# A change to a kernel

A Trainium2 kernel in raw Bass. Each change is traced through the code before it is run; then its result is given, and at the end why.

## The inputs

From the reference program:

~~~python
D_MODEL = 1024
BATCH = 1
SEQ = 512
DEPTH = 1
DEC_BATCH = 8
DEC_SEQ = 16
PAST_LEN = 1024
CHUNK = 64
CONV_W = 4
LRU_WIDTH = 1024
LRU_HEADS = 8
LRU_BLOCK = LRU_WIDTH // LRU_HEADS
LRU_C = 8.0
D_INNER = 2 * D_MODEL
SSD_HEAD_DIM = 64
SSD_HEADS = D_INNER // SSD_HEAD_DIM
SSD_GROUPS = 4
HEADS_PER_GROUP = SSD_HEADS // SSD_GROUPS
D_STATE = 128
SSD_CONV_DIM = D_INNER + 2 * SSD_GROUPS * D_STATE
N_BRANCH = 2
FFN_DIM = 2816
EPS = 1e-6
IN_COLS = 2 * LRU_WIDTH + D_INNER + SSD_CONV_DIM + SSD_HEADS + N_BRANCH * D_MODEL
kernel_name = 'hybrid_rglru_ssd_macaron_stream_step'
~~~

The reference program's inputs, by name, type and shape:

~~~text
x_prompt: float32 [1, 512, 1024]
x_sample: float32 [8, 16, 1024]
state_lru_conv: float32 [1, 8, 3, 1024]
state_lru_h: float32 [1, 8, 1024]
state_ssd_conv: float32 [1, 8, 3, 3072]
state_ssd_h: float32 [1, 8, 32, 64, 128]
norm_ffn1_g: float32 [1, 1024]
ffn1_w_up: float32 [1, 1024, 5632]
ffn1_w_down: float32 [1, 2816, 1024]
norm_mix_g: float32 [1, 1024]
w_in: float32 [1, 1024, 9248]
b_gate: float32 [1, 2048]
lru_conv_w: float32 [1, 4, 1024]
lru_conv_b: float32 [1, 1024]
lru_w_rg: float32 [1, 8, 128, 128]
lru_b_rg: float32 [1, 1024]
lru_w_ig: float32 [1, 8, 128, 128]
lru_b_ig: float32 [1, 1024]
lru_lambda: float32 [1, 1024]
ssd_conv_w: float32 [1, 4, 3072]
ssd_conv_b: float32 [1, 3072]
ssd_dt_bias: float32 [1, 32]
ssd_A_log: float32 [1, 32]
ssd_D: float32 [1, 32]
ssd_norm_g: float32 [1, 2048]
w_br_lru: float32 [1, 1024, 1024]
w_br_ssd: float32 [1, 2048, 1024]
w_out: float32 [1, 1024, 1024]
norm_ffn2_g: float32 [1, 1024]
ffn2_w_up: float32 [1, 1024, 5632]
ffn2_w_down: float32 [1, 2816, 1024]
norm_final_g: float32 [1024]
~~~

## The kernel

This version passes the check below. Parts that the changes do not touch are left out, as marked.

~~~python
from contextlib import ExitStack
import concourse.bass as bass
from concourse import mybir
F32 = mybir.dt.float32
F32R = mybir.dt.float32r
ACT = mybir.ActivationFunctionType
ALU = mybir.AluOpType
P = 128
D_MODEL = 1024
SEQ, DEC_B, DEC_L = 512, 8, 16
TOK = SEQ + DEC_B * DEC_L
HALF = TOK // 2
KT = D_MODEL // P
NT = TOK // P
FFN = 2816
FFN_GROUPS = [8, 8, 6]
HEADS, HD, NS = 32, 64, 128
GROUPS, HPG = 4, 8
PAIRS = HPG // 2
D_INNER = 2048
CONV_TILES = KT + 24
COL_GATE, COL_Z, COL_XBC, COL_DT, COL_MIX = 1024, 2048, 4096, 7168, 7200
# ... lines 23 to 27 left out
TINY = 1e-30
GELU_C, GELU_A = 0.7978845608028654, 0.044715
UP_UNITS = [2 * n for n in FFN_GROUPS]
# ... lines 31 to 45 stand in the diff
U_FFN2, O_FFN2 = U_OUT + KT, O_OUT + KT
U_END, O_FIN = U_FFN2 + FFN_UNITS, O_FFN2 + FFN_UNITS
V_SCW, V_SCB, V_LCB = 0, 96, 120
# ... lines 49 to 51 left out
SQ_FFN1, SQ_MIX, SQ_GRP, SQ_FFN2 = 0, KT, 2 * KT, 2 * KT + GROUPS * SQG
XN_FFN1, XN_MIX, XN_GRP, XN_FFN2 = 0, KT, 2 * KT, 2 * KT + GROUPS * PAIRS
LV_P, LV_Q, LV_LA, LV_IX, LV_V, LV_U0, LV_AH, LV_U1, LV_A0, LV_SCAN, LV_Y = range(1, 12)
# ... lines 55 to 73 stand in the diff
    return buf[:, bass.ds(i, 1), :].rearrange("p o n -> p (o n)")
def halves(ap):
    return ap.rearrange("p (h c) -> p h c", h=2)
def sampled(ap):
    return ap.rearrange("p (b c) -> p b c", b=DEC_B)
def layer(nc, x_prompt, x_sample, state_lru_conv, state_lru_h, state_ssd_conv, state_ssd_h,
# ... lines 80 to 85 left out
    ctx = ExitStack()
    with ctx:
        def sb(stack, name, shape, dt=F32):
            return stack.enter_context(nc.sbuf_tensor(name, shape, dt))
        s = {n: ctx.enter_context(nc.semaphore(n)) for n in SEMAPHORES}
        resid = sb(ctx, "resid", [P, KT, TOK])
        act_hi = sb(ctx, "act_hi", [P, KT, TOK], F32R)
        act_lo = sb(ctx, "act_lo", [P, KT, TOK], F32R)
# ... lines 94 to 96 left out
        ident = sb(ctx, "ident", [P, P])
        ones = sb(ctx, "ones", [P, P])
        le_mask = sb(ctx, "le_mask", [P, 2, P])
# ... lines 100 to 106 stand in the diff
        tail = sb(ctx, "tail", [P, CONV_TILES, TAIL])
        h0_lru = sb(ctx, "h0_lru", [P, KT, DEC_B])
        h_tail = sb(ctx, "h_tail", [P, KT, 1 + DEC_B])
# ... lines 110 to 133 left out
        mix = ExitStack()
# ... lines 135 to 149 left out
        with ExitStack() as sc:
            dt_x, dt_e, dt_w, dt_l, dt_row, da_row, keep, e_row = (
                sb(sc, n, [HEADS, TOK]) for n in
                ("dt_x", "dt_e", "dt_w", "dt_l", "dt_row", "da_row", "keep", "e_row"))
            with ExitStack() as lru:
                w_gates = sb(lru, "w_gates", [P, 2, P])
                xc, t_r, t_i, l_a, l_t2, l_a2, l_u, g_2, g_q, g_t, h_seq = (
# ... lines 157 to 165 stand in the diff
            lmat = sb(sc, "lmat", [P, HPG, P])
            cbm = sb(sc, "cbm", [P, P])
            b_tok = sb(sc, "b_tok", [P, P])
# ... lines 169 to 177 stand in the diff
            with ExitStack() as dc:
                m_hi = sb(dc, "m_hi", [P, HPG, P], F32R)
                m_lo = sb(dc, "m_lo", [P, HPG, P], F32R)
# ... lines 181 to 186 left out
        pu = [ctx.enter_context(nc.psum_tensor(f"pu{i}", [P, 2, 512], F32)) for i in range(2)]
        pn = [ctx.enter_context(nc.psum_tensor(f"pn{i}", [P, 2, 512], F32)) for i in range(2)]
        x_spill = nc.dram_tensor("x_spill", [P, KT * TOK], F32, kind="Internal").ap()
        e_spill = nc.dram_tensor("e_spill", [HEADS, TOK], F32, kind="Internal").ap()
# ... lines 191 to 194 left out
        def out(o):
            return pu[o % 2][:, :, 0:HALF]
        FFNS = ((U_FFN1, O_FFN1, 0, ffn1_w_up[0], ffn1_w_down[0]),
                (U_FFN2, O_FFN2, 22, ffn2_w_up[0], ffn2_w_down[0]))
        W_IN = w_in[0]
# ... lines 200 to 208 left out
        def _(sp):
            def load(k, base, per, i, src, nk=KT, wide=False):
                side = (base + k) % 2
                if not (isinstance(i, int) and base + per * i + k < 2):
                    sp.wait_ge(s["w_lo_done"], per * i + (base + k - 1))
                dst = w_raw[:, side, 0:nk, :]
                if wide:
                    dst = w_raw[:, side, :, :].rearrange("p (k two) c -> p k (two c)", two=2)
                sp.dma_start(dst, src).then_inc(s[f"w_in{side}"], 16)
            def cols(w, c, k0=0, nk=KT, width=P):
                return w[k0 * P:(k0 + nk) * P, bass.ds(c, width)].rearrange("(k p) c -> p k c", p=P)
            def load_ffn(u, o, ci, w_up, w_down, first):
                tile0 = 0
                for gi, n, uu, _, _, ud, _ in ffn_plan(u, o, ci):
# ... lines 223 to 230 left out
                    with sp.Fori(0, KT // 2) as i:
                        for k in range(2):
                            load(k, ud, 2, i, cols(w_down, i * (2 * P) + k * P, tile0, n), n)
                    tile0 += n
            for t in range(NT):
# ... lines 236 to 246 stand in the diff
                for k in range(2):
                    load(4 + k, U_GRP, GRP_UNITS, g, cols(W_IN, g * P + (COL_XBC + D_INNER + k * 512)))
# ... lines 249 to 256 left out
            sp.wait_ge(s["gate_out"], GROUPS * 64)
# ... lines 258 to 268 left out
            for t in range(NT):
# ... lines 270 to 272 left out
                if t < NT - 1:
                    sp.wait_ge(s["y_dma"], 16 * (t + 1))
            sp.wait_ge(s["y_dma"], 16 * NT)
        @block.gpsimd
        def _(pool):
            steps = [0]
            def chain(ins):
                steps[0] += 1
                ins.then_inc(s["const"], 1)
                pool.wait_ge(s["const"], steps[0])
            chain(pool.memset(ident[:, :], 0.0))
            chain(pool.affine_select(out=ident[:, :], in_=ident[:, :], compare_op=ALU.not_equal, fill=1.0,
                                     base=0, pattern=[[-1, P]], channel_multiplier=1))
            chain(pool.memset(ones[:, :], 1.0))
# ... lines 287 to 293 stand in the diff
                chain(pool.affine_select(out=gt_mask[:, m, :], in_=gt_mask[:, m, :], compare_op=ALU.is_ge,
                                         fill=0.0, base=-1, pattern=[[-1, P]], channel_multiplier=1))
            for mask, inner in ((sampled(le_mask[:, 1, :]), [[0, DEC_L]]), (sampled(gt_mask[:, 1, :]), [[0, DEC_L]]),
                                (seq_mask[:, :], [])):
                chain(pool.affine_select(out=mask, in_=mask, compare_op=ALU.is_ge, fill=0.0, base=0,
# ... lines 299 to 309 stand in the diff
            pool.memset(acc_ssd[:, 1:KT, :], 0.0).then_inc(s["acc_zero"], 1)
            def history(n, c):
                pool.wait_ge(s["conv"], n * 7 + 1)
                dst = ext[:, EXT_P:EXT].rearrange("p (b c) -> p b c", b=DEC_B)[:, :, 0:HIST]
                src = tail[:, bass.ds(c, 1), HIST:TAIL].rearrange("p o (b w) -> p (o b) w", b=DEC_B)
                pool.tensor_copy(dst, src).then_inc(s["hist_in"], 1)
            def last_rows(n, c):
                pool.wait_ge(s["ext_in"], n * 3 + 3)
                dst = tail[:, bass.ds(c, 1), :].rearrange("p o w -> p (o w)")
                pool.tensor_copy(dst[:, 0:HIST], ext[:, SEQ:EXT_P]).then_inc(s["tail_in"], 1)
                src = ext[:, EXT_P:EXT].rearrange("p (b c) -> p b c", b=DEC_B)[:, :, DEC_L:DEC_L + HIST]
                pool.tensor_copy(dst[:, HIST:TAIL].rearrange("p (b w) -> p b w", b=DEC_B), src).then_inc(s["tail_in"], 1)
                pool.wait_ge(s["tail_in"], n * 2 + 2)
            def lru_front(j):
                pool.wait_ge(s["gates_mm"], j + 1)
                pool.dma_start(w_gates[:, 0, :], lru_w_rg[0, bass.ds(j, 1)].rearrange("o i j -> i (o j)")).then_inc(s["wg_in"], 16)
                pool.dma_start(w_gates[:, 1, :], lru_w_ig[0, bass.ds(j, 1)].rearrange("o i j -> i (o j)")).then_inc(s["wg_in"], 16)
                history(j, j)
                last_rows(j, j)
            def lru_tails(j):
                pool.wait_ge(s["lru_v"], j * LV + LV_SCAN)
                dst = h_tail[:, bass.ds(j, 1), :].rearrange("p o b -> p (o b)")
# ... lines 332 to 350 stand in the diff
                        pool.dma_start(h0[qq][:, a, :, :], h_src[bass.ds(g * PAIRS + (2 * qq + a), 1)].rearrange(
                            "o r b n -> r (o b) n")).then_inc(s[f"h0_in{qq}"], 16)
# ... lines 353 to 356 left out
                    history(n, c)
                    last_rows(n, c)
# ... lines 359 to 364 stand in the diff
                        if part is da_hr:
                            col = col.bitcast(F32)
                        pool.tensor_tensor(dst[:, :, :], col.unsqueeze(2).to_broadcast([P, HPG, P]), le,
                                           ALU.mult).then_inc(s["m_built"], 1)
# ... lines 369 to 376 stand in the diff
                pool.wait_ge(s["gate_out"], g * 64 + 48)
            pool.wait_ge(s["out_free"], O_TAIL)
# ... lines 379 to 386 left out
            pool.dma_start(g_fin[:, :], norm_final_g.rearrange("(o d) -> o d", o=1).to_broadcast([P, D_MODEL])).then_inc(s["gfin"], 16)
# ... lines 388 to 390 left out
        def _(pe):
# ... lines 392 to 405 left out
            def unit(ub, ob, per_u, per_o, i, hi, lo, nk=KT, ready=None):
                pe.wait_ge(s["w_lo_done"], i * per_u + (ub + 1))
                open_out(i * per_o + ob)
                products(out(ob), ub % 2, [(t, t) for t in range(nk)], hi, lo, ready)
# ... lines 410 to 415 left out
            def ffn(u, o, ci, sq0, xn0):
                norm_sum(sq0 + KT)
                cut = ("xh_done", "xl_done", xn0, 0)
                for gi, n, uu, ou, cc, ud, od in ffn_plan(u, o, ci):
                    with pe.Fori(0, n) as i:
                        for k in range(2):
                            unit(uu + k, ou + k, 2, 2, i, act_hi, act_lo,
                                 ready=cut if gi == 0 and k == 0 else None)
# ... lines 424 to 451 left out
            def lru_gates(j):
                pe.wait_ge(s["wg_in"], j * 32 + 32)
                pe.wait_ge(s["conv"], j * 7 + 8)
                for w in range(2):
                    for h in range(2):
# ... lines 457 to 476 stand in the diff
                          start=True, stop=True)
            pe.matmul(pn[1][:, 1, 0:(NT - 1) * HEADS], ones[:, :],
# ... lines 479 to 486 stand in the diff
                def sv(t, step):
                    pe.wait_ge(s["ssd_v"], g * SV_GRP + (SV * t + step))
                def scores(t):
                    tile = slice(t * P, (t + 1) * P)
                    if t == 0:
                        pe.wait_ge(s["xb_out"], g * 6 + 6)
                    else:
                        sv(t - 1, SV_T2)
                    for q in range(PAIRS):
                        ins = pe.transpose(pn[0][:, 0, q * P:(q + 1) * P], xf[:, q, tile], ident[:, :])
                    ins.then_inc(s["ssd_p"], 1)
                    pe.transpose(pn[0][:, 1, 0:P], xf[:, PAIRS, tile], ident[:, :])
# ... lines 499 to 509 stand in the diff
                            ins = pe.matmul(pn[1][:, b, :], gt_r[:, t // (NT - 1), :],
                                            m[:, 4 * b:4 * b + 4, :].rearrange("p h l -> p (h l)"),
                                            start=(part == 0), stop=(part == 1))
                    ins.then_inc(s["ssd_p"], 1)
                def inner(t):
                    sv(t, SV_G)
                    for h in range(HPG):
                        r = HD * (h % 2)
# ... lines 518 to 539 stand in the diff
                    if t < NT - 2:
                        grp_unit(UG_Z + t + 1)
# ... lines 542 to 544 left out
                    if t == 0:
                        pe.wait_ge(s["ht_zero"], g + 1)
# ... lines 547 to 550 left out
                    ins.then_inc(s["ssd_p"], 1)
# ... lines 552 to 566 left out
                def from_states(qq):
                    for a in range(2):
                        q = 2 * qq + a
                        pe.wait_ge(s["out_free"], g * GRP_OUTS + (O_GRP + OG_OLD[qq] + a + 1))
# ... lines 571 to 575 left out
                def new_states(qq):
                    for a in range(2):
                        o = O_GRP + OG_NEW[qq] + a
# ... lines 579 to 586 stand in the diff
                old_states(0)
                gate_unit(1)
# ... lines 589 to 591 left out
                pe.wait_ge(s["bseq"], g + 1)
                new_states(0)
                from_states(1).then_inc(s["ssd_p"], 1)
# ... lines 595 to 598 left out
                for r in range(4):
                    pe.wait_ge(s["w_lo_done"], g * GRP_UNITS + (U_GRP + UG_BR + r + 1))
                    for m in range(2):
                        o = O_GRP + OG_BR + 2 * r + m
                        open_out(g * GRP_OUTS + o)
                        products(out(o), (U_GRP + UG_BR + r) % 2, [(k, 2 * k + m) for k in range(PAIRS)], yn_hi, yn_lo,
                                 ready=("xh_done", "xl_done", g * PAIRS + XN_GRP, 0)
                                 if r == 0 and m == 0 else None)
            with pe.Fori(0, KT // 2) as i:
                for m in range(2):
                    unit(U_MRG + m, O_MRG + m, 2, 2, i, yl_hi, yl_lo,
                         ready=("yl_hi_done", "yl_lo_done", 0, 0) if m == 0 else None)
# ... lines 611 to 621 left out
            with pe.Fori(0, KT // 2) as i:
                for k in range(2):
                    unit(U_OUT + k, O_OUT + k, 2, 2, i, act_hi, act_lo,
                         ready=("mh_done", "ml_done", 0, 0) if k == 0 else None)
# ... lines 626 to 634 left out
        def _(act):
# ... lines 636 to 639 left out
            def take(u, o, per_u, per_o, i):
                act.wait_ge(s["out_ready"], i * per_o + (o + 1))
                cut_weights(u + 2, per_u, i)
# ... lines 643 to 658 left out
            def ffn(u, o, ci, n_norm, xn0, final):
# ... lines 660 to 663 left out
                for gi, n, uu, ou, cc, ud, od in ffn_plan(u, o, ci):
# ... lines 665 to 670 left out
                    last = final and gi == len(FFN_GROUPS) - 1
# ... lines 672 to 677 left out
            rows = [(ssd_conv_w[0].rearrange("w (k p) -> (w k) p", p=P), 0, 0),
# ... lines 679 to 684 left out
            for src, t, r in rows:
                act.dma_start(vec_rows[r:r + src.shape[0], t, :], src).then_inc(s["params"], 16)
            act.dma_start(hist_rows[:, 0:D_MODEL], state_lru_conv[0].rearrange("b w c -> (b w) c")).then_inc(s["params"], 16)
            act.dma_start(hist_rows[:, D_MODEL:], state_ssd_conv[0].rearrange("b w c -> (b w) c")).then_inc(s["params"], 16)
            act.dma_start(h0_rows[:, :], state_lru_h[0]).then_inc(s["params"], 16)
# ... lines 690 to 696 stand in the diff
            def lru_decay():
                lam = vec[:, V_LAM:V_LAM + KT]
# ... lines 699 to 710 left out
            def to_ext(o, per_o, i, n):
                act.wait_ge(s["hist_in"], n + 2)
                act.activation(ext[:, HIST:HIST + HALF], pu[o % 2][:, 0, 0:HALF], ACT.Copy).then_inc(s["ext_in"], 1)
                act.activation(ext[:, HIST + HALF:EXT_P], pu[o % 2][:, 1, 0:SEQ - HALF], ACT.Copy).then_inc(s["ext_in"], 1)
                act.activation(ext[:, EXT_P:EXT].rearrange("p (b c) -> p b c", b=DEC_B)[:, :, HIST:],
                               sampled(pu[o % 2][:, 1, SEQ - HALF:HALF]), ACT.Copy).then_inc(s["ext_in"], 1)
            def lru_front(j):
                take(U_LRU, O_LRU, 2, 2, j)
                to_ext(O_LRU, 2, j, j)
            def lru_head(j, last=False):
                def lv(step):
# ... lines 722 to 730 stand in the diff
                lv(LV_P)
                act.activation(halves(t_i[:, :]), pn[1][:, :, 0:HALF], ACT.Tanh, scale=0.5,
                               bias=v(j + V_BI)).then_inc(s["lru_a"], 1)
                lv(LV_Q)
                act.activation(g_t[:, :], g_q[:, :], ACT.Tanh, scale=GELU_C).then_inc(s["lru_a"], 1)
                lv(LV_LA)
                act.activation(l_a[:, :], t_r[:, :], ACT.Exp).then_inc(s["lru_a"], 1)
                act.activation(l_t2[:, :], t_r[:, :], ACT.Tanh).then_inc(s["lru_a"], 1)
                la(LA_A)
                act.activation(l_a2[:, :], l_a[:, :], ACT.Square).then_inc(s["lru_a"], 1)
                if not last:
# ... lines 742 to 750 stand in the diff
            act.wait_ge(s["dt_a"], 1)
            act.activation(dt_e[:, :], dt_e[:, :], ACT.Exp, scale=-1.0).then_inc(s["dt_a"], 1)
            act.activation(head_vec[:, 2:3], head_vec[:, 1:2], ACT.Exp).then_inc(s["dt_a"], 1)
            act.wait_ge(s["dt_v"], 4)
# ... lines 755 to 765 stand in the diff
                    k = UG_Z + q
                    take(U_GRP + k, O_GRP + k, GRP_UNITS, GRP_OUTS, g)
                    act.wait_ge(s["out_free"], g * GRP_OUTS + (O_GRP + k))
                    act.activation(halves(rtmp[:, :]), out(O_GRP + k), ACT.Tanh, scale=0.5).then_inc(s["z_th"], 1)
# ... lines 770 to 790 left out
                for t in range(NT):
                    act.wait_ge(s["ssd_p"], g * SP_GRP + (SP * t + SP_CB))
                    act.activation(b_tok[:, :], pn[0][:, 1, 0:P], ACT.Copy).then_inc(s["ssd_a"], 1)
                    act.wait_ge(s["ssd_p"], g * SP_GRP + (SP * t + SP_SEG))
                    act.activation(lmat[:, :, :].rearrange("p (b h) l -> p b (h l)", b=2), pn[1][:, :, :],
                                   ACT.Exp).then_inc(s["ssd_a"], 1)
# ... lines 797 to 800 left out
                    else:
                        for k in range(PAIRS):
                            act.wait_ge(s["yz"], g * SQG + (k + 1))
# ... lines 804 to 811 stand in the diff
                        act.dma_start(hp_dst[:, bass.ds(g * PAIRS, PAIRS), :], hp_rows[:, :, :]).then_inc(s["hp_out"], 16)
                for qq in range(2):
                    for a in range(2):
                        act.wait_ge(s["out_free"], g * GRP_OUTS + (O_GRP + OG_NEW[qq] + a + 1))
# ... lines 816 to 853 left out
        def _(dve):
            def stt(dst, a, scalar, b, op0, op1):
                return dve.scalar_tensor_tensor(out=dst, in0=a, scalar=scalar, in1=b, op0=op0, op1=op1)
# ... lines 857 to 861 left out
            def take(u, o, per_u, per_o, i, ahead=True):
                if ahead:
                    cut_weights(u + 2, per_u, i)
                dve.wait_ge(s["out_ready"], i * per_o + (o + 1))
# ... lines 866 to 894 left out
            def ffn(u, o, ci, n_norm, xn0, gain, final):
# ... lines 896 to 898 left out
                for gi, n, uu, ou, cc, ud, od in ffn_plan(u, o, ci):
# ... lines 900 to 905 left out
                        dve.tensor_tensor(halves(ff_h[:, :]), halves(ff_a[:, :]), out(ou + 1), ALU.mult).then_inc(s["out_free"], 1)
# ... lines 907 to 909 left out
                    last = final and gi == len(FFN_GROUPS) - 1
# ... lines 911 to 946 left out
            dve.tensor_copy(gt_r[:, :, :], gt_mask[:, :, :]).then_inc(s["gtr"], 1)
# ... lines 948 to 959 left out
            dve.tensor_copy(h0_lru[:, :, :].rearrange("p k b -> p (k b)"), pu[1][:, 1, 0:KT * DEC_B]).then_inc(s["out_free"], 1)
# ... lines 961 to 963 left out
            def convolve(dst, n, per_o, i, o, w, step, bias):
                dve.wait_ge(s["ext_in"], n * 3 + 3)
                es_ = ext[:, EXT_P:EXT].rearrange("p (b c) -> p b c", b=DEC_B)
                dp, ds = dst[:, 0:SEQ], sampled(dst[:, SEQ:TOK])
                dve.tensor_scalar(dp, ext[:, 0:SEQ], v(w), v(bias), ALU.mult, ALU.add).then_inc(s["out_free"], 1)
                dve.tensor_scalar(ds, es_[:, :, 0:DEC_L], v(w), v(bias), ALU.mult, ALU.add).then_inc(s["conv"], 1)
                for k in range(1, 4):
                    if k == 1:
                        dve.wait_ge(s["out_free"], i * per_o + (o + 1))
                    else:
                        dve.wait_ge(s["conv"], n * 7 + (2 * k - 1))
                    stt(dp, ext[:, k:k + SEQ], v(w + step * k), dp, ALU.mult, ALU.add).then_inc(s["conv"], 1)
                    dve.wait_ge(s["conv"], n * 7 + 2 * k)
                    stt(ds, es_[:, :, k:k + DEC_L], v(w + step * k), ds, ALU.mult, ALU.add).then_inc(s["conv"], 1)
            def lru_front(j):
                take(U_LRU, O_LRU, 2, 2, j)
                convolve(xc, j, 2, j, O_LRU, j + V_LCW, KT, j + V_LCB)
            def lru_head(j, last=False):
                def lv(step):
                    dve.wait_ge(s["lru_v"], j * LV + step)
                def la(step):
# ... lines 985 to 991 stand in the diff
                lv(LV_P)
                done(dve.tensor_tensor(halves(g_q[:, :]), halves(g_q[:, :]), out(O_LRU + r), ALU.mult))
                la(LA_TI)
                done(dve.tensor_scalar(t_r[:, :], t_r[:, :], 1.0, lru_c[:, bass.ds(j, 1)], ALU.add, ALU.mult))
                done(stt(t_i[:, :], t_i[:, :], 1.0, xc[:, :], ALU.add, ALU.mult))
                la(LA_TG)
                stt(halves(g_t[:, :]), halves(g_t[:, :]), 1.0, out(O_LRU + r), ALU.add, ALU.mult).then_inc(s["out_free"], 1)
                la(LA_A2)
                done(stt(l_t2[:, :], l_a2[:, :], 1.0, l_t2[:, :], ALU.add, ALU.mult))
                if not last:
                    lv(LV_IX)
                    lru_front(j + 1)
                la(LA_SQ)
                done(stt(l_u[:, :], t_i[:, :], 0.5, l_u[:, :], ALU.mult, ALU.mult))
                a0, u0 = l_a[:, SEQ:TOK:DEC_L], l_u[:, SEQ:TOK:DEC_L]
                done(dve.tensor_tensor(l_ah[:, :], a0, h0_lru[:, bass.ds(j, 1), :].rearrange("p o b -> p (o b)"), ALU.mult))
                lv(LV_AH)
                done(dve.tensor_tensor(u0, u0, l_ah[:, :], ALU.add))
                done(dve.memset(a0, 0.0))
                lv(LV_A0)
                dve.wait_ge(s["htail_in"], j * 2 + 1)
                done(dve.tensor_tensor_scan(h_seq[:, :], l_a[:, :], l_u[:, :], 0.0, ALU.mult, ALU.add))
# ... lines 1014 to 1022 stand in the diff
            chained("dt_v", 0, dve.memset(keep[:, 0:SEQ:P], 0.0), 2)
            chained("dt_v", 0, dve.memset(keep[:, SEQ:TOK:DEC_L], 0.0), 3)
            dve.wait_ge(s["dt_a"], 3)
            chained("dt_v", 0, dve.tensor_scalar(dt_w[:, :], dt_e[:, :], 1.0, None, ALU.add), 4)
            chained("dt_v", 0, dve.tensor_scalar(dt_row[:, :], dt_w[:, :], -1.0, TINY, ALU.add, ALU.add), 5)
            chained("dt_v", 0, dve.reciprocal(dt_row[:, :], dt_row[:, :]), 6)
            dve.wait_ge(s["dt_a"], 4)
            chained("dt_v", 0, stt(dt_l[:, :], dt_l[:, :], TINY, dt_e[:, :], ALU.add, ALU.mult), 7)
            chained("dt_v", 0, dve.tensor_tensor(dt_l[:, :], dt_l[:, :], dt_row[:, :], ALU.mult), 8)
            chained("dt_v", 0, stt(dt_row[:, :], dt_x[:, :], 0.0, dt_l[:, :], ALU.max, ALU.add), 9)
# ... lines 1033 to 1041 stand in the diff
            lru_head(KT - 1, True)
            with dve.Fori(0, GROUPS) as g:
                def done(ins):
                    ins.then_inc(s["ssd_v"], 1)
                def sp_(t, step):
                    dve.wait_ge(s["ssd_p"], g * SP_GRP + (SP * t + step))
                def sa(t, step):
# ... lines 1049 to 1054 stand in the diff
                    k = UG_Z + q
                    take(U_GRP + k, O_GRP + k, GRP_UNITS, GRP_OUTS, g)
                    dve.wait_ge(s["z_th"], g * PAIRS + (q + 1))
                    stt(halves(sz[:, q, :]), halves(rtmp[:, :]), 1.0, out(O_GRP + k), ALU.add, ALU.mult).then_inc(s["out_free"], 1)
                def gate(f):
                    take(U_GRP + UG_MIX + f, O_GRP + OG_MIX[f], GRP_UNITS, GRP_OUTS, g)
                    dve.wait_ge(s["gate_th"], g * 4 + (f + 1))
                    dve.tensor_scalar(gate_buf[f], gate_buf[f], 1.0, None, ALU.add).then_inc(s["out_free"], 1)
                for k in range(PAIRS + 2):
                    take(U_GRP + k, O_GRP + k, GRP_UNITS, GRP_OUTS, g)
                    c = g * PAIRS + k if k < PAIRS else g + (16 + 4 * (k - PAIRS))
# ... lines 1066 to 1073 stand in the diff
                    sp_(t, SP_CB)
                    sa(t, SA_BT)
                    done(dve.tensor_tensor(cbm[:, :], pn[0][:, 1, P:2 * P], le_mask[:, t // (NT - 1), :], ALU.mult))
# ... lines 1077 to 1086 left out
                    else:
                        def old_states(qq):
                            for a in range(2):
                                o = O_GRP + OG_OLD[qq] + a
                                dve.wait_ge(s["out_ready"], g * GRP_OUTS + (o + 1))
                                dve.tensor_copy(h0_t[:, a, :, :].rearrange("p (c b) n -> p c (b n)", c=2),
                                                pu[o % 2][:, :, :]).then_inc(s["out_free"], 1)
# ... lines 1094 to 1100 stand in the diff
                            for a in range(2):
                                o = O_GRP + OG_NEW[qq] + a
                                dve.wait_ge(s["out_ready"], g * GRP_OUTS + (o + 1))
                                dve.wait_ge(s["hs_step"], g * 4 + (2 * qq + a + 1))
# ... lines 1105 to 1110 stand in the diff
                            dve.tensor_tensor(xf[:, q, 0:SEQ], xf[:, q, 0:SEQ], sz[:, q, 0:SEQ], ALU.mult).then_inc(s["yz"], 1)
                        clear_sum(g + 2)
# ... lines 1113 to 1115 left out
                        old_states(1)
                        new_states(0)
# ... lines 1118 to 1126 stand in the diff
                    if t < NT - 1:
                        done(dve.tensor_tensor(ht[:, :, :], ht[:, :, :], per_head(e_tot[:, t, bass.ds(g * HPG, HPG)]), ALU.mult))
                        sv(t, SV_H0)
                        sp_(t, SP_ST)
# ... lines 1131 to 1138 stand in the diff
                        dve.tensor_copy(hp_rows[:, :, :].rearrange("p q n -> p (q n)"), pn[1][:, 1, :]).then_inc(s["hp_cp"], 1)
                sv(NT - 1, SV_Y_LAST)
                ys = xf[:, 0:PAIRS, SEQ:TOK]
                dve.tensor_tensor(ys, ys, sz[:, :, SEQ:TOK], ALU.mult).then_inc(s["yz"], 1)
                dve.wait_ge(s["sq_done"], g * SQG + (SQ_GRP + SQG))
                sampled_sum = rvar[:, SEQ:TOK]
                for q in range(PAIRS):
                    ins = dve.tensor_tensor(sampled_sum, sampled_sum, squares[:, 0, q * P:(q + 1) * P], ALU.add)
# ... lines 1147 to 1162 left out
                        dve.tensor_tensor(acc, acc, out(o), ALU.add).then_inc(s["out_free"], 1)
# ... lines 1164 to 1175 left out
                    dve.tensor_tensor(halves(m_a[:, :]), halves(gates[:, m, 0:TOK]), out(O_MRG + m), ALU.mult).then_inc(s["out_free"], 1)
# ... lines 1177 to 1186 left out
                dve.tensor_copy(dst.rearrange("p (b c) -> p b c", b=2), pu[o % 2][0:rows_, :, :]).then_inc(s["out_free"], 1)
# ... lines 1188 to 1194 left out
                        halves(feature_tile(x_res, i * 2 + k)), ALU.mult, ALU.add).then_inc(s["out_free"], 1)
# ... lines 1196 to 1236 left out
~~~

## The check

Each version is built for the chip and then run in the instruction-level simulator with its race detector on. The run must end, and the outputs must be finite and agree with the reference within bounds. A version can fail by a data race, a semaphore race, a deadlock, NaN or inf, wrong values, a read of memory that it has not written, or a refusal by the build. The simulator fills memory that was never written with NaN and refuses most reads of bytes that still belong to an earlier tile.

## Change 1, to the kernel above

~~~diff
--- before.py
+++ after.py
@@ -31,15 +31,15 @@
 FFN_UNITS = sum(UP_UNITS) + 8 * len(FFN_GROUPS)
 PRE_OUTS = 2 + 2 * NT
 U_FFN1, O_FFN1 = 0, PRE_OUTS
-U_LRU, O_LRU = U_FFN1 + FFN_UNITS, O_FFN1 + FFN_UNITS
-U_DT, O_DT = U_LRU + 2 * KT - 1, O_LRU + 2 * KT - 1
+U_DT, O_DT = U_FFN1 + FFN_UNITS, O_FFN1 + FFN_UNITS
+U_LRU, O_LRU = U_DT + 1, O_DT + 1
 GRP_UNITS, GRP_OUTS = 18, 30
 UG_Z, UG_MIX, UG_BR = 6, 10, 14
 OG_Z = 6
 OG_MIX = (10, 13, 20, 21)
 OG_OLD, OG_NEW = (11, 14), (16, 18)
 OG_BR = 22
-U_GRP, O_GRP = U_DT + 2, O_DT + 2
+U_GRP, O_GRP = U_LRU + 2 * KT, O_LRU + 2 * KT
 U_MRG, O_MRG = U_GRP + GROUPS * GRP_UNITS, O_GRP + GROUPS * GRP_OUTS
 O_TAIL, TAIL_OUTS = O_MRG + KT, 5
 U_OUT, O_OUT = U_MRG + KT, O_TAIL + TAIL_OUTS
@@ -55,19 +55,20 @@
 LV = 11
 LA_G2, LA_TR, LA_TI, LA_TG, LA_A, LA_T2, LA_A2, LA_SQ = range(1, 9)
 LA = 8
-SA_BT, SA_L, SA_ES = 1, 2, 3
-SA = 3
+SA_BT, SA_L = 1, 2
+SA = 2
 SV_CBM, SV_XD, SV_XDD, SV_G, SV_T1, SV_T2, SV_H0, SV_H1, SV_Y = range(1, 10)
 SV, SV_Y_LAST = 9, 7
 SV_GRP = 4 * SV + SV_Y_LAST
-SP_XT, SP_CB, SP_SEG, SP_YD, SP_E, SP_YO, SP_ST = range(1, 8)
-SP, SP_GRP = 7, 4 * 7 + 6
+SP_XT, SP_CB, SP_SEG, SP_YD, SP_YO, SP_ST = range(1, 7)
+SP, SP_GRP = 6, 4 * 6 + 5
+ES_PER = ((NT + 1) // 2 * 32, NT // 2 * 32)
 DT_V, DT_A = 16, 8
-N_PARAMS, N_CONST = 17, 18
+N_PARAMS, N_CONST = 19, 17
 SEMAPHORES = """const xin0 xin1 xin2 xin3 xin4 params w_in0 w_in1 w_hi_done w_lo_done out_ready out_free
 sq_clear sq_done sq_part sq_added sq_summed ln_ready rs_act rs_step xn_done xh_done xl_done ff_th ff_hi ff_lo start_v start_a
-hist_in ext_in conv tail_in wg_in gates_mm lru_v lru_a htail_in spill e_out eg_in
-dt_v dt_a dt_p gtr xb_th xb_out z_th eq_mm eq_cp m_built ht_zero ssd_p ssd_a ssd_v bseq
+hist_in ext_in conv tail_in wg_in gates_mm lru_v lru_a htail_in spill e_out es_in0 es_in1
+dt_v dt_a dt_p gtr xb_th xb_out z_th m_built ht_zero ssd_p ssd_a ssd_v bseq
 h0_in0 h0_in1 hs_step hs_out hp_mm hp_cp hp_out yz acc_zero gate_th gate_out gate_in0 gate_in1 mg_b mg_v yl_hi_done yl_lo_done
 mh_done ml_done reload tails_out gfin fin_a fin_v y_dma""".split()
 def feature_tile(buf, i):
@@ -100,7 +101,8 @@
         gt_mask = sb(ctx, "gt_mask", [P, 2, P])
         gt_r = sb(ctx, "gt_r", [P, 2, P], F32R)
         seq_mask = sb(ctx, "seq_mask", [P, DEC_B])
-        sel = sb(ctx, "sel", [HPG, PAIRS, P])
+        half_mask = sb(ctx, "half_mask", [P, DEC_B // 2])
+        d_skip = sb(ctx, "d_skip", [P, GROUPS * PAIRS])
         vec = sb(ctx, "vec", [P, 240])
         lam_t = sb(ctx, "lam_t", [P, 8, KT])
         lru_c = sb(ctx, "lru_c", [P, KT])
@@ -157,9 +159,6 @@
                     sb(lru, n, [P, TOK]) for n in
                     ("xc", "t_r", "t_i", "l_a", "l_t2", "l_a2", "l_u", "g_2", "g_q", "g_t", "h_seq"))
                 l_ah = sb(lru, "l_ah", [P, DEC_B])
-        e_g = sb(mix, "e_g", [HPG, TOK])
-        d_g = sb(mix, "d_g", [HPG, 1])
-        eq = sb(mix, "eq", [P, PAIRS * (DEC_B + 1)])
         xf = sb(mix, "xf", [P, PAIRS + 2, TOK])
         sz = sb(mix, "sz", [P, PAIRS, TOK])
         with ExitStack() as sc:
@@ -169,9 +168,9 @@
             xd = sb(sc, "xd", [P, HPG, HD])
             xdd = sb(sc, "xdd", [P, HPG, HD])
             ht = sb(sc, "ht", [P, HPG, HD])
-            b_seq = sb(sc, "b_seq", [P, DEC_B, NS])
+            b_seq = sb(sc, "b_seq", [P, DEC_B // 2, NS])
             h0_t = sb(sc, "h0_t", [P, 2, DEC_B, NS])
-            es = sb(sc, "es", [P, PAIRS * P])
+            es = sb(sc, "es", [P, 2, PAIRS, P])
             y_t = sb(sc, "y_t", [P, PAIRS, P])
             hp_rows = sb(sc, "hp_rows", [P, PAIRS, NS])
             h0_a = sb(sc, "h0_a", [P, 2, DEC_B, NS])
@@ -236,11 +235,10 @@
                 src = x_prompt[0, t * P:(t + 1) * P, :] if t < NT - 1 else x_sample.rearrange("b l d -> (b l) d")
                 sp.dma_start(x_rows[:, t, :], src).then_inc(s[f"xin{t}"], 16)
             load_ffn(*FFNS[0], True)
-            with sp.Fori(0, KT - 1) as j:
+            load(0, U_DT, 1, 0, cols(W_IN, COL_DT))
+            with sp.Fori(0, KT) as j:
                 for k in range(2):
                     load(k, U_LRU, 2, j, cols(W_IN, j * P + k * COL_GATE))
-            for k, c in enumerate(((KT - 1) * P, COL_DT, (KT - 1) * P + COL_GATE)):
-                load(k, U_LRU, 2, KT - 1, cols(W_IN, c))
             with sp.Fori(0, GROUPS) as g:
                 for k in range(PAIRS):
                     load(k, U_GRP, GRP_UNITS, g, cols(W_IN, g * 512 + (COL_XBC + k * P)))
@@ -287,7 +285,6 @@
             chain(pool.memset(le_mask[:, :, :], 1.0))
             chain(pool.memset(gt_mask[:, :, :], 1.0))
             chain(pool.memset(seq_mask[:, :], 1.0))
-            chain(pool.memset(sel[:, :, :], 0.0))
             for m in range(2):
                 chain(pool.affine_select(out=le_mask[:, m, :], in_=le_mask[:, m, :], compare_op=ALU.is_ge,
                                          fill=0.0, base=0, pattern=[[1, P]], channel_multiplier=-1))
@@ -299,11 +296,9 @@
                                          pattern=[[-DEC_L, DEC_B]] + inner, channel_multiplier=1))
                 chain(pool.affine_select(out=mask, in_=mask, compare_op=ALU.is_ge, fill=0.0, base=DEC_L - 1,
                                          pattern=[[DEC_L, DEC_B]] + inner, channel_multiplier=-1))
-            v4 = sel[:, :, :].rearrange("h q (two p) -> h q two p", two=2)
-            chain(pool.affine_select(out=v4, in_=v4, compare_op=ALU.not_equal, fill=1.0, base=0,
-                                     pattern=[[-2, PAIRS], [-1, 2], [0, HD]], channel_multiplier=1))
+            chain(pool.tensor_tensor(half_mask[:, :], seq_mask[:, 0:DEC_B // 2], seq_mask[:, DEC_B // 2:], ALU.add))
             assert steps[0] == N_CONST, steps
-            pool.wait_ge(s["out_free"], O_LRU)
+            pool.wait_ge(s["out_free"], O_DT)
             pool.dma_start(x_spill, resid[:, :, :].rearrange("p k t -> p (k t)")).then_inc(s["spill"], 16)
             pool.memset(ext[:, 0:HIST], 0.0).then_inc(s["hist_in"], 1)
             pool.memset(acc_ssd[:, 0, :], 0.0).then_inc(s["htail_in"], 1)
@@ -332,19 +327,23 @@
                 pool.tensor_copy(dst[:, 0:1], h_seq[:, SEQ - 1:SEQ]).then_inc(s["htail_in"], 1)
                 pool.tensor_copy(dst[:, 1:1 + DEC_B], h_seq[:, SEQ + DEC_L - 1:TOK:DEC_L]).then_inc(s["htail_in"], 1)
             lru_front(0)
+            pool.wait_ge(s["dt_a"], 5)
+            pool.dma_start(e_spill, e_row[:, :]).then_inc(s["e_out"], 16)
             with pool.Fori(0, KT - 1) as j:
                 lru_front(j + 1)
                 lru_tails(j)
             lru_tails(KT - 1)
             pool.wait_ge(s["dt_v"], DT_V)
             pool.wait_ge(s["dt_a"], DT_A)
-            pool.dma_start(e_spill, e_row[:, :]).then_inc(s["e_out"], 16)
             pool.wait_ge(s["e_out"], 16)
             with pool.Fori(0, GROUPS) as g:
                 pool.wait_ge(s["out_free"], g * GRP_OUTS + O_GRP)
-                pool.dma_start(e_g[:, :], e_spill[bass.ds(g * HPG, HPG), :]).then_inc(s["eg_in"], 16)
-                with nc.allow_non_contiguous_dma(reason="one number per head"):
-                    pool.dma_start(d_g[:, :], ssd_D[0, bass.ds(g * HPG, HPG)].rearrange("(h o) -> h o", o=1)).then_inc(s["eg_in"], 16)
+                def load_decay(t):
+                    rows = e_spill[bass.ds(g * HPG, HPG), t * P:(t + 1) * P].rearrange("(q two) c -> two q c", two=2)
+                    for two in range(2):
+                        pool.dma_start(es[two * HD:(two + 1) * HD, t % 2, :, :],
+                                       rows[two:two + 1].to_broadcast([HD, PAIRS, P])).then_inc(s[f"es_in{t % 2}"], 16)
+                load_decay(0)
                 pool.memset(ht[:, :, :], 0.0).then_inc(s["ht_zero"], 1)
                 def load_state(qq):
                     for a in range(2):
@@ -359,6 +358,7 @@
                 for t in range(NT):
                     if t > 0:
                         pool.wait_ge(s["ssd_p"], g * SP_GRP + (SP * (t - 1) + SP_SEG))
+                        load_decay(t)
                     le = le_mask[:, t // (NT - 1), :].unsqueeze(1).to_broadcast([P, HPG, P])
                     for part, dst in ((da_hr, m_hi), (da_lo, m_lo)):
                         col = part[:, t, bass.ds(g * HPG, HPG)]
@@ -369,8 +369,8 @@
                 pool.wait_ge(s["ssd_p"], g * SP_GRP + (SP * (NT - 1) + SP_SEG))
                 load_state(1)
                 pool.wait_ge(s["ssd_a"], g * (SA * NT) + (SA * (NT - 1) + SA_BT))
-                pool.tensor_tensor(b_seq[:, :, :], b_tok[:, :].unsqueeze(1).to_broadcast([P, DEC_B, NS]),
-                                   seq_mask[:, :].unsqueeze(2).to_broadcast([P, DEC_B, NS]),
+                pool.tensor_tensor(b_seq[:, :, :], b_tok[:, :].unsqueeze(1).to_broadcast([P, DEC_B // 2, NS]),
+                                   half_mask[:, :].unsqueeze(2).to_broadcast([P, DEC_B // 2, NS]),
                                    ALU.mult).then_inc(s["bseq"], 1)
                 pool.wait_ge(s["hs_out"], g * 64 + 64)
                 pool.wait_ge(s["hp_out"], g * 16 + 16)
@@ -457,20 +457,22 @@
                         ins = pe.matmul(pn[w][:, h, 0:HALF], w_gates[:, w, :], xc[:, h * HALF:(h + 1) * HALF],
                                         start=True, stop=True)
                 ins.then_inc(s["gates_mm"], 1)
-            with pe.Fori(0, KT - 1) as j:
+            def lru_pair(j):
                 for k in range(2):
-                    unit(U_LRU + k, O_LRU + k, 2, 2, j, act_hi, act_lo,
-                         ready=("xh_done", "xl_done", XN_MIX, 0) if k == 0 else None)
+                    unit(U_LRU + k, O_LRU + k, 2, 2, j, act_hi, act_lo)
                 lru_gates(j)
-            for k in range(3):
-                unit(U_LRU + k, O_LRU + k, 2, 2, KT - 1, act_hi, act_lo)
-            pe.wait_ge(s["conv"], 7 * KT + 1)
+            unit(U_DT, O_DT, 1, 1, 0, act_hi, act_lo, ready=("xh_done", "xl_done", XN_MIX, 0))
+            lru_pair(0)
+            unit(U_LRU, O_LRU, 2, 2, 1, act_hi, act_lo)
             pe.wait_ge(s["dt_v"], 12)
+            pe.wait_ge(s["lru_a"], LA_TI)
             for kind, row in enumerate((dt_row, da_row)):
                 for t in range(NT):
                     c = (kind * NT + t) * HEADS
                     ins = pe.transpose(pn[0][:, 0, c:c + HEADS], row[:, t * P:(t + 1) * P], ident[0:HEADS, 0:HEADS])
             ins.then_inc(s["dt_p"], 1)
+            unit(U_LRU + 1, O_LRU + 1, 2, 2, 1, act_hi, act_lo)
+            pe.wait_ge(s["gtr"], 1)
             pe.wait_ge(s["dt_v"], 14)
             for t in range(NT):
                 pe.matmul(pn[1][:, 0, t * HEADS:(t + 1) * HEADS], gt_mask[:, t // (NT - 1), :], da_col[:, t, :],
@@ -479,8 +481,9 @@
                       da_col[:, 0:NT - 1, :].rearrange("p t h -> p (t h)"),
                       start=True, stop=True).then_inc(s["dt_p"], 1)
             pe.wait_ge(s["dt_a"], DT_A)
-            lru_gates(KT - 1)
-            pe.wait_ge(s["gtr"], 1)
+            lru_gates(1)
+            with pe.Fori(2, KT) as j:
+                lru_pair(j)
             with pe.Fori(0, GROUPS) as g:
                 def grp_unit(k, nk=KT):
                     unit(U_GRP + k, O_GRP + k, GRP_UNITS, GRP_OUTS, g, act_hi, act_lo)
@@ -499,11 +502,9 @@
                     pe.matmul(pn[0][:, 1, P:2 * P], xf[:, PAIRS, tile], xf[:, PAIRS + 1, tile],
                               start=True, stop=True).then_inc(s["ssd_p"], 1)
                     pe.wait_ge(s["m_built"], g * (2 * NT) + (2 * t + 2))
-                    if t == 0:
-                        pe.wait_ge(s["eq_cp"], g + 1)
-                    elif t < NT - 1:
+                    if 0 < t < NT - 1:
                         sv(t - 1, SV_H1)
-                    else:
+                    elif t == NT - 1:
                         pe.wait_ge(s["hp_cp"], g + 1)
                     for b in range(2):
                         for part, m in enumerate((m_hi, m_lo)):
@@ -518,22 +519,10 @@
                         ins = pe.matmul(pn[0][r:r + HD, 0, (h // 2) * P:(h // 2 + 1) * P], xd[:, h, :], lmat[:, h, :],
                                         start=True, stop=True)
                     ins.then_inc(s["ssd_p"], 1)
-                    for q in range(PAIRS):
-                        ins = pe.matmul(pn[1][:, 0, q * P:(q + 1) * P], sel[:, q, :], e_g[:, t * P:(t + 1) * P],
-                                        start=True, stop=True)
-                    ins.then_inc(s["ssd_p"], 1)
                 def gate_unit(f):
                     unit(U_GRP + UG_MIX + f, O_GRP + OG_MIX[f], GRP_UNITS, GRP_OUTS, g, act_hi, act_lo)
                 for k in range(PAIRS + 2):
                     grp_unit(k)
-                pe.wait_ge(s["eg_in"], g * 32 + 32)
-                for q in range(PAIRS):
-                    c = q * (DEC_B + 1)
-                    pe.matmul(pn[1][:, 0, c:c + DEC_B], sel[:, q, :], e_g[:, SEQ + DEC_L - 1:TOK:DEC_L],
-                              start=True, stop=True)
-                    ins = pe.matmul(pn[1][:, 0, c + DEC_B:c + DEC_B + 1], sel[:, q, :], d_g[:, :],
-                                    start=True, stop=True)
-                ins.then_inc(s["eq_mm"], 1)
                 grp_unit(UG_Z)
                 for t in range(NT - 1):
                     scores(t)
@@ -579,8 +568,9 @@
                         open_out(g * GRP_OUTS + o)
                         q = 2 * qq + a
                         for b in range(2):
-                            ins = pe.matmul(pu[o % 2][:, b, :], xdd[:, 2 * q:2 * q + 2, :].rearrange("p h d -> p (h d)"),
-                                            b_seq[:, 4 * b:4 * b + 4, :].rearrange("p b n -> p (b n)"),
+                            rows = slice(b * HD, (b + 1) * HD)
+                            ins = pe.matmul(pu[o % 2][:, b, :], xdd[rows, 2 * q:2 * q + 2, :].rearrange("p h d -> p (h d)"),
+                                            b_seq[rows, :, :].rearrange("p b n -> p (b n)"),
                                             start=True, stop=True)
                         ins.then_inc(s["out_ready"], 1)
                 scores(NT - 1)
@@ -690,7 +680,11 @@
             with nc.allow_non_contiguous_dma(reason="one number per head"):
                 act.dma_start(head_vec[:, 0:1], ssd_dt_bias[0].rearrange("(h o) -> h o", o=1)).then_inc(s["params"], 16)
                 act.dma_start(head_vec[:, 1:2], ssd_A_log[0].rearrange("(h o) -> h o", o=1)).then_inc(s["params"], 16)
-            assert len(rows) + 5 == N_PARAMS
+                by_pair = ssd_D[0].rearrange("(q two) -> two q", two=2)
+                for two in range(2):
+                    act.dma_start(d_skip[two * HD:(two + 1) * HD, :],
+                                  by_pair[two:two + 1].to_broadcast([HD, GROUPS * PAIRS])).then_inc(s["params"], 16)
+            assert len(rows) + 7 == N_PARAMS
             act.wait_ge(s["const"], N_CONST)
             cut_weights(0, 2, 0)
             cut_weights(1, 2, 0)
@@ -722,9 +716,8 @@
                     act.wait_ge(s["lru_v"], j * LV + step)
                 def la(step):
                     act.wait_ge(s["lru_a"], j * LA + step)
-                r = 2 if last else 1
-                take(U_LRU + r, O_LRU + r, 2, 2, j)
-                act.activation(halves(g_2[:, :]), out(O_LRU + r), ACT.Square).then_inc(s["lru_a"], 1)
+                take(U_LRU + 1, O_LRU + 1, 2, 2, j)
+                act.activation(halves(g_2[:, :]), out(O_LRU + 1), ACT.Square).then_inc(s["lru_a"], 1)
                 act.wait_ge(s["gates_mm"], j + 2)
                 act.activation(halves(t_r[:, :]), pn[0][:, :, 0:HALF], ACT.Tanh, scale=0.5,
                                bias=v(j + V_BR)).then_inc(s["lru_a"], 1)
@@ -742,9 +735,6 @@
                     lru_front(j + 1)
                 lv(LV_V)
                 act.activation(l_u[:, :], l_t2[:, :], ACT.Sqrt, scale=-1.0).then_inc(s["lru_a"], 1)
-            lru_front(0)
-            with act.Fori(0, KT - 1) as j:
-                lru_head(j)
             take(U_DT, O_DT, 1, 1, 0)
             act.wait_ge(s["out_free"], O_DT + 1)
             act.activation(dt_e[:, :], dt_x[:, :], ACT.Abs).then_inc(s["dt_a"], 1)
@@ -755,11 +745,15 @@
             act.activation(dt_l[:, :], dt_w[:, :], ACT.Ln).then_inc(s["dt_a"], 1)
             act.wait_ge(s["dt_v"], 12)
             act.activation(e_row[:, :], e_row[:, :], ACT.Exp).then_inc(s["dt_a"], 1)
+            lru_front(0)
+            lru_head(0)
             act.wait_ge(s["dt_v"], 14)
             act.activation(da_hr[:, :, :], da_col[:, :, :], ACT.Copy).then_inc(s["dt_a"], 1)
             act.wait_ge(s["dt_p"], 2)
             act.activation(dd_col[:, :, :].rearrange("p t h -> p (t h)"), pn[1][:, 0, 0:NT * HEADS], ACT.Exp).then_inc(s["dt_a"], 1)
             act.activation(e_tot[:, :, :].rearrange("p t h -> p (t h)"), pn[1][:, 1, 0:(NT - 1) * HEADS], ACT.Exp).then_inc(s["dt_a"], 1)
+            with act.Fori(1, KT - 1) as j:
+                lru_head(j)
             lru_head(KT - 1, True)
             with act.Fori(0, GROUPS) as g:
                 def silu_z(q):
@@ -804,8 +798,6 @@
                             square_tile(g * SQG + (SQ_GRP + k), k % 2, xf[:, k, 0:SEQ])
                         gate(1)
                         gate_store(1)
-                    act.wait_ge(s["ssd_p"], g * SP_GRP + (SP * t + SP_E))
-                    act.activation(es[:, :], pn[1][:, 0, :], ACT.Copy).then_inc(s["ssd_a"], 1)
                     if t == NT - 2:
                         gate_store(0)
                         act.wait_ge(s["hp_cp"], g + 1)
@@ -985,7 +977,7 @@
                     dve.wait_ge(s["lru_a"], j * LA + step)
                 def done(ins):
                     ins.then_inc(s["lru_v"], 1)
-                r = 2 if last else 1
+                r = 1
                 take(U_LRU + r, O_LRU + r, 2, 2, j)
                 la(LA_G2)
                 done(dve.tensor_scalar(g_q[:, :], g_2[:, :], GELU_A, 1.0, ALU.mult, ALU.add))
@@ -1014,9 +1006,6 @@
                 lv(LV_SCAN)
                 dve.wait_ge(s["out_free"], j * 2 + (O_LRU + r + 1))
                 done(stt(feature_tile(resid, j), g_t[:, :], 0.5, h_seq[:, :], ALU.mult, ALU.mult))
-            lru_front(0)
-            with dve.Fori(0, KT - 1) as j:
-                lru_head(j)
             take(U_DT, O_DT, 1, 1, 0)
             dve.tensor_scalar(halves(dt_x[:, :]), out(O_DT)[0:HEADS], head_vec[:, 0:1], None, ALU.add).then_inc(s["out_free"], 1)
             chained("dt_v", 0, dve.memset(keep[:, :], 1.0), 1)
@@ -1033,9 +1022,13 @@
             chained("dt_v", 0, dve.tensor_scalar(head_vec[:, 3:4], head_vec[:, 2:3], -1.0, None, ALU.mult), 10)
             chained("dt_v", 0, dve.tensor_scalar(da_row[:, :], dt_row[:, :], head_vec[:, 3:4], None, ALU.mult), 11)
             chained("dt_v", 0, dve.tensor_tensor_scan(e_row[:, :], keep[:, :], da_row[:, :], 0.0, ALU.mult, ALU.add), 12)
+            lru_front(0)
+            lru_head(0)
             dve.wait_ge(s["dt_p"], 1)
             chained("dt_v", 0, dve.tensor_copy(dt_col[:, :, :].rearrange("p t h -> p (t h)"), pn[0][:, 0, 0:NT * HEADS]), 13)
             chained("dt_v", 0, dve.tensor_copy(da_col[:, :, :].rearrange("p t h -> p (t h)"), pn[0][:, 0, NT * HEADS:2 * NT * HEADS]), 14)
+            with dve.Fori(1, KT - 1) as j:
+                lru_head(j)
             dve.wait_ge(s["dt_a"], DT_A)
             chained("dt_v", 0, dve.tensor_tensor(da_lo[:, :, :], da_col[:, :, :], da_hr[:, :, :].bitcast(F32), ALU.subtract), 15)
             chained("dt_v", 0, dve.tensor_tensor(dd_col[:, :, :], dd_col[:, :, :], dt_col[:, :, :], ALU.mult), 16)
@@ -1049,6 +1042,8 @@
                     dve.wait_ge(s["ssd_a"], g * (SA * NT) + (SA * t + step))
                 def sv(t, step):
                     dve.wait_ge(s["ssd_v"], g * SV_GRP + (SV * t + step))
+                def decay_in(t):
+                    dve.wait_ge(s[f"es_in{t % 2}"], g * ES_PER[t % 2] + (t // 2 + 1) * 32)
                 def per_head(ap):
                     return ap.unsqueeze(2).to_broadcast([P, HPG, HD])
                 def silu_z(q):
@@ -1066,8 +1061,6 @@
                     convolve(xf[:, k, :], g * 6 + (KT + k), GRP_OUTS, g, O_GRP + k, c + V_SCW, 24, c + V_SCB)
                     dve.wait_ge(s["xb_th"], g * 6 + (k + 1))
                     stt(xf[:, k, :], rtmp[:, :], 1.0, xf[:, k, :], ALU.add, ALU.mult).then_inc(s["xb_out"], 1)
-                dve.wait_ge(s["eq_mm"], g + 1)
-                dve.tensor_copy(eq[:, :], pn[1][:, 0, 0:PAIRS * (DEC_B + 1)]).then_inc(s["eq_cp"], 1)
                 silu_z(0)
                 for t in range(NT):
                     tile = slice(t * P, (t + 1) * P)
@@ -1094,7 +1087,7 @@
                         def decay_states(qq):
                             for a in range(2):
                                 q = 2 * qq + a
-                                dec = eq[:, q * (DEC_B + 1):q * (DEC_B + 1) + DEC_B]
+                                dec = es[:, t % 2, q, DEC_L - 1:P:DEC_L]
                                 dve.tensor_tensor(h0[qq][:, a, :, :], h0[qq][:, a, :, :],
                                                   dec.unsqueeze(2).to_broadcast([P, DEC_B, NS]), ALU.mult).then_inc(s["hs_step"], 1)
                         def new_states(qq):
@@ -1105,6 +1098,7 @@
                                 hv = h0[qq][:, a, :, :].rearrange("p (c b) n -> p c (b n)", c=2)
                                 dve.tensor_tensor(hv, hv, pu[o % 2][:, :, :], ALU.add).then_inc(s["out_free"], 1)
                         old_states(0)
+                        decay_in(t)
                         decay_states(0)
                         sv(NT - 2, SV_Y)
                         for q in range(PAIRS):
@@ -1118,9 +1112,9 @@
                         decay_states(1)
                         new_states(1)
                     sp_(t, SP_YO)
-                    sa(t, SA_ES)
+                    decay_in(t)
                     yv = y_t[:, :, :].rearrange("p q l -> p (q l)")
-                    done(dve.tensor_tensor(yv, pn[0][:, 1, :], es[:, :], ALU.mult))
+                    done(dve.tensor_tensor(yv, pn[0][:, 1, :], es[:, t % 2, :, :].rearrange("p q l -> p (q l)"), ALU.mult))
                     sv(t, SV_T1)
                     done(dve.tensor_tensor(yv, yv, pn[0][:, 0, :], ALU.add))
                     sv(t, SV_T2)
@@ -1131,8 +1125,7 @@
                         hv = ht[:, :, :].rearrange("p h d -> p (h d)")
                         done(dve.tensor_tensor(hv, hv, pn[1][:, 1, :], ALU.add))
                     for q in range(PAIRS):
-                        c = q * (DEC_B + 1) + DEC_B
-                        ins = stt(xf[:, q, tile], xf[:, q, tile], eq[:, c:c + 1], y_t[:, q, :], ALU.mult, ALU.add)
+                        ins = stt(xf[:, q, tile], xf[:, q, tile], d_skip[:, bass.ds(g * PAIRS + q, 1)], y_t[:, q, :], ALU.mult, ALU.add)
                     done(ins)
                     if t == NT - 2:
                         dve.wait_ge(s["hp_mm"], g + 1)
~~~

### Trace

1. Hunks in order.
 - Constants: the DT unit moves ahead of the LRU units. SA drops to 2, SP to 6, and ES_PER, N_PARAMS 19 and N_CONST 17 are set.
 - Semaphores: eg_in, eq_mm and eq_cp go; es_in0 and es_in1 come.
 - Buffers: sel, e_g, d_g and eq go. half_mask and d_skip come. b_seq halves and es becomes [P, 2, PAIRS, P].
 - SP: DT weights load first, then eight LRU pairs.
 - Pool: the sel setup goes, half_mask is added, the e_spill store is earlier, and load_decay(t) DMAs into es.
 - PE: DT unit first, DT transposes and column sums inside the second LRU step, E and eq matmuls removed, new_states contracts over 64 rows per bank.
 - ACT: two d_skip DMAs, DT chain before the LRU, es copy removed.
 - DVE: the same reordering; decay_in waits; es and d_skip replace eq.

2. Unit numbering. U_LRU + 2*KT = U_DT + 17. Before, U_GRP was U_LRU + 15 + 2, also 17 past the FFN end. U_GRP is therefore unchanged. `load(0, U_DT, 1, 0, ...)` waits w_lo_done U_DT-1. The LRU load at j=0, k=0 waits U_LRU-1 = U_DT. The chain is unbroken, and sides follow base+k in load and base in unit.

3. Counts.
 - Pool constants: ident 2, ones 1, three mask memsets, four affine_selects over m, six for the sequence masks, and half_mask 1 make 17.
 - ssd_p: XT, CB, SEG, YD, YO, ST is six per tile and five at the last, so 29 = SP_GRP.
 - es_in0 gets tiles 0, 2, 4 at 32 each = 96; es_in1 gets tiles 1, 3 = 64. ES_PER is (96, 64). decay_in(4) at g=0 waits 96, the full total of three loads, and it does not accept a partial one unless a later load is in flight. The next slot-0 load is the next group's, issued after this group's outputs are freed.

4. DT ordering. dt_a reaches 5 at the Exp of e_row, after dt_v 12, and Pool stores e_row on `pool.wait_ge(s["dt_a"], 5)`. Pool's lru_front(0) before it needs gates_mm 1, the zero-block and conv steps as before, none of which needs that store. PE transposes wait dt_v 12 and LA_TI = 3, which ends ACT's reads of both pn tensors for j=0. dt_v 13 and 14 copy pn[0]. lru_gates(1) waits DT_A = 8, which lies behind dt_p 2, itself behind dt_v 14. No overwrite is early.

5. Could this deadlock? DVE's lru_head(0) calls lru_front(1), needing output O_LRU+2; PE issues `unit(U_LRU, O_LRU, 2, 2, 1, ...)` before waiting dt_v 12 and lru_a. ACT's lru_head(0) reaches its LA_TI without the transposes. PE then waits dt_v 14, which DVE does once lru_head(0) is over. ACT reaches dt_a 6 to 8 the same way. No cycle appears in the printed lines.

6. Is new_states legal and right? half_mask[p, b] is 1 when p//16 is b or b+4. Rows 0..63 select sequences 0..3 into bank 0, rows 64..127 select 4..7 into bank 1. Start partitions 0 and 64 are allowed row positions, and the two row tiles write different banks, which the Trainium skill's PSUM page requires of row tiles that write at the same time. Each output is 4*128 = 512 fp32, one bank.

7. d_skip. `(q two) -> two q` puts head 2q+two on half two, and column g*PAIRS+q is the pair. ACT queues both loads in params, whose total was raised to 19; the params waits are left out.

8. es reuse in steady state. load_decay(t) for t > 0 follows SP_SEG of t-1. PE's scores(t-1) waited SV_T2 of t-2, so the SV_T1 read of slot t%2 is finished. At t=1, SEG(0) follows xb_out of this group, which follows the previous group's DVE work. load_decay(0) for g > 0 waits out_free of the whole previous group, whose last adds on DVE come after es reads. These close.

9. es at g=0 is a different question, since es lives in a stack whose space the LRU buffers held. What bytes does it take? Measure from the start of the sc stack that holds the dt rows, allocating in order.
 - Old owners: eight dt rows of 640*4 = 2560 B end at 20480. w_gates (1024) ends at 21504. Eleven buffers of 2560 follow: xc 21504, t_r 24064, t_i 26624, l_a 29184, l_t2 31744, l_a2 34304, l_u 36864, g_2 39424, g_q 41984, g_t 44544, h_seq 47104..49664; then l_ah.
 - New owners, both stacks closed: xf 15360, sz to 25600, lmat to 29696, cbm to 30208, b_tok to 30720, xd to 32768, xdd to 34816, ht to 36864, b_seq (now 2048) to 38912, h0_t (8192) to 47104, es 47104..51200.
 
 Slot 0 is 47104..49152, so it lies on h_seq columns 0..511. Before the change e_g, d_g and eq took over 2700 B more in front and b_seq 2048 more, placing es past 49696, beyond every LRU buffer.

10. Who still reads h_seq when load_decay(0) is issued? DVE's last step is `done(stt(feature_tile(resid, j), g_t[:, :], 0.5, h_seq[:, :], ...))`, LV_Y = 11. Pool's waits before the DMA, one at a time:
 - lru_tails(KT-1) waits `j * LV + LV_SCAN`, step 10 and not 11.
 - dt_v 16 is reached before DVE's lru_head(KT-1, True).
 - dt_a 8 is reached even earlier.
 - e_out 16 concerns only the spill.
 - out_free O_GRP: its last increment is the g_t stt `.then_inc(s["out_free"], 1)`, which precedes the scan.
 
 None covers LV_Y. DVE waits for SCAN and starts its 640-element read at about the time Pool starts its tail copies. The DMA write to h_seq's bytes and this read are unordered.

11. Pool's own tail copy also reads `h_seq[:, SEQ - 1:SEQ]`, column 511, inside slot 0, and increments htail_in. Pool does not wait on that count before starting the DMA, so that pair has no completion wait either.

12. Did the old code hit the same with ht? The ht memset follows the same waits, but ht now sits at 34816..36864, on l_a2, whose last read fed l_t2 well before the scan. The new h0 tiles start past 51200 and are clear of the old range. Only es slot 0 meets a live buffer.

13. Weighing. Numbering, counts, half contraction and DT reordering hold. The fault is the first group's `load_decay(0)`: a DMA write into es overlapping h_seq, unordered with DVE's final LRU product. It rests on in-order stack allocation, which the context managers imply. The missing order exists on every schedule, so the race detector should report it before any value is compared. A data race is forecast.

Verdict before the run: it fails with a data race (chance of passing: 9 in 100).

### Result

The version failed with a data race.

~~~text
RaceCondition: Single-core race (core 0)
WRITE(es) without proper synchronization with prior op READ(h_seq) which is DVE instruction #438, but this WRITE is only synchronized with DVE instructions through #437. The current op is SDMA packets on SWDGE queue 0 (qPoolDynamic) engines 0,1,2,3,4,5,6,7,8,9,10,11,12,13,14,15 (#18 on engine 0).
Prior Instruction I-6655 : DVE TensorScalarPtr wait:S[out_free]>=97 out=[dt.float32@resid_set+4480:[[5120, 128], [1, 640]]] in=[dt.float32@g_t_set:[[640, 128], [1, 640]], 0.5, dt.float32@h_seq_set:[[640, 128], [1, 640]]] op0=AluOpType.mult reverse0=False op1=AluOpType.mult reverse1=False apply_transpose=False is_tensor_scalar_addr=False is_scalar_tensor_tensor=True is_tensor_tensor_scan=False negate_second_output=False  update:S[lru_v]++1
Current Instruction I-786 :  PL DMACopy out=[dt.float32@es_set:[[1024, 64], [128, 4], [1, 128]], R64[Pool_bcreg0_lo:Pool_bcreg0_hi]] in=[dt.float32@e_spill_set:R[Pool_tmp_784][[0, 64], [1280, 4], [1, 128]], R64[Pool_bcreg0_lo:Pool_bcreg0_hi]] queue=qPoolDynamic mode=Copy oob_is_err=True cce_op=AluOpType.bypass single_packet=False ant_dge_precooked=False  update:S[es_in0]+=16
~~~

## Trying a fix

Steps 9 to 11 already found this fault. The message's WRITE(es), es_in0, is `load_decay(0)`; READ(h_seq), DVE #438, is the LV_Y product, one past #437. A repair needs lru_v KT * LV = 88, and htail_in 2 * KT + 1 = 17 for step 11's copies.

~~~diff
--- before.py
+++ after.py
@@ -337,4 +337,6 @@
             pool.wait_ge(s["dt_a"], DT_A)
             pool.wait_ge(s["e_out"], 16)
+            pool.wait_ge(s["lru_v"], KT * LV)
+            pool.wait_ge(s["htail_in"], 2 * KT + 1)
             with pool.Fori(0, GROUPS) as g:
                 pool.wait_ge(s["out_free"], g * GRP_OUTS + O_GRP)
~~~

Both waits stand before the first DMA into es, so the last DVE product and Pool's tail copies have finished with h_seq. DVE's last step needs htail_in only at 15 and nothing from Pool's group loop, so no cycle should arise. Both counts are final totals. The remaining risk is a later fault in the groups, which the run never reached: es slot reuse, the decay layout or the half contraction. Each looks ordered in the printed lines. Chance of passing: 85 in 100.

The patched version passed the check.

The run confirms that waiting for all 88 counts of `lru_v` ends the reported race, and that no other fault shows in the simulator; the patched version was not run on a chip. It cures the fault and keeps the change whole. Neither wait was tested alone. The patch gives up overlap of the first group's Pool work with DVE's last LRU product. Placing `es` clear of `h_seq` is another mend.

## Why change 1 failed

The rule that decides the case is that a write into reused bytes must be ordered after every earlier read of them has finished. It comes from the message; the Trainium skill's overview calls unsynchronised access to the same memory a real hazard, so a chip run could get a wrong product. Before the change `es` lay past the LRU buffers, and it was written by ACT's copy behind SP_E, not by an early DMA.

The trace in hindsight. Steps 9 and 10 decided it, and they hold: the byte sum and the list of Pool's waits.

Step 9 rested on in-order stack allocation, an inference that the reported overlap supports. Step 7 left the `params` waits open because those lines are left out; the patched version's pass suggests that they suffice in the simulator. Step 5's doubt about deadlock is settled for the simulator in the same way.

Step 11's second pair, Pool's tail copy of column 511 against the DMA, is likely real, but the message does not name it. The patched version covers it with the `htail_in` wait for 17, and no run has the `lru_v` wait without that one.

To carry over. When a change removes or shrinks buffers ahead of others in a reused stack, recompute which dead buffers each later one now covers. Then check that the first writer, a DMA above all, is ordered after the last reads have finished: by a wait for the reader's own increment, or for one that comes only after it, or, where the engine that issues the writer did the read itself, by an explicit drain, and not by a wait for the step before it.
